# A change to a kernel

A Trainium2 kernel in raw Bass. Each change is traced through the code before it is run; then its result is given, and at the end why.

## The inputs

From the reference program:

~~~python
D_MODEL = 1024
BATCH = 1
SEQ = 256
DEPTH = 2
GRID_W = 64
CTX_LEN = 256
HEAD_DIM = 64
MIX_HEADS = D_MODEL // HEAD_DIM
A_Q_HEADS = MIX_HEADS // 2
A_KV_HEADS = A_Q_HEADS // 4
B_Q_HEADS = MIX_HEADS - A_Q_HEADS
B_KV_HEADS = B_Q_HEADS // 4
WINDOW = 128
BLOCK = 128
NA_ROWS = 8
NA_COLS = 16
NA_QCOLS = 16
NA_KCOLS = NA_QCOLS + NA_COLS
C_HEADS = D_MODEL // (2 * HEAD_DIM)
C_V_DIM = 2 * HEAD_DIM
D_FF = 4 * D_MODEL
ROPE_THETA = 10000.0
EPS = 1e-6
A_QW = A_Q_HEADS * HEAD_DIM
A_KVW = A_KV_HEADS * HEAD_DIM
B_QW = B_Q_HEADS * HEAD_DIM
B_KVW = B_KV_HEADS * HEAD_DIM
EVEN_WIDTHS = (A_QW, A_KVW, A_KVW, B_QW, B_KVW, B_KVW)
EVEN_IN = A_QW + 2 * A_KVW + B_QW + 2 * B_KVW
EVEN_OUT = A_QW + B_QW
C_QKW = C_HEADS * 2 * HEAD_DIM
C_VW = C_HEADS * C_V_DIM
ODD_IN = 2 * C_QKW + C_VW
A_HEADS = 6
A_NOPE = 64
A_ROPE = 32
A_V = 64
Q_LORA = 768
KV_LORA = 256
B_HEADS = 6
DILATED_PATTERNS = ((128, 1), (512, 4), (2048, 16))
C_HEADS_2 = 4
IDX_HEADS = 8
IDX_DIM = 64
def setup_inputs(seed=0):
    out = dict(first_inputs(seed))
    for name, value in second_inputs(seed + 1).items():
        if name != "x":
            out[name + "_2"] = value
    return out
def setup_inputs(seed=0):
    import zlib
    import numpy as np
    out = dict(_drawn_inputs(seed))
    spreads = {}
    factors = {'norm1_g': 5.11,
     'a_sink': 8.0,
     'b_rpb': 8.0,
     'lam_q1': 8.0,
     'lam_k1': 3.142,
     'lam_q2': 3.138,
     'subln_g': 6.192,
     'b_ada_2': 5.642,
     'q_norm_g_2': 8.0,
     'kv_norm_g_2': 8.0}
    for name, (base, spread) in spreads.items():
        noise = np.random.default_rng([zlib.crc32(name.encode()), seed]).standard_normal(out[name].shape)
        drawn = base * np.exp(spread * noise) if base else spread * noise
        out[name] = jnp.asarray(drawn.astype(out[name].dtype))
    for name, factor in factors.items():
        out[name] = (out[name] * factor).astype(out[name].dtype)
    return out
~~~

## The kernel

This version passes the check below. Parts that the changes do not touch are left out, as marked.

~~~python
import math
from contextlib import ExitStack
import concourse.bass as bass
import numpy as np
from concourse import mybir
F32 = mybir.dt.float32
F32R = mybir.dt.float32r
ALU = mybir.AluOpType
ACT = mybir.ActivationFunctionType
AX = mybir.AxisListType
P = 128
D = 1024
KT = D // P
N = 256
# ... lines 15 to 17 left out
ADA_N = 384
GROUP = 4 * ADA_N
QUARTERS = 4
# ... lines 21 to 25 left out
C_ID, C_ONE, C_RQ, C_RM = 0, 128, 256, 384
C_COS, C_SIN, C_COSM, C_SINM = 512, 768, 1024, 1280
C_WIN, C_NBR, C_CAU = 1536, 2048, 2560
# ... lines 29 to 34 left out
U_L0_OUT = L0_FM + 2
U_L0_MLP = U_L0_OUT + KT
MLP_UNITS = QUARTERS * 16
U_L1 = U_L0_MLP + MLP_UNITS
L1_FM = 16
U_L1_OUT = U_L1 + L1_FM + 8
U_L1_MLP = U_L1_OUT + KT
U_B2 = U_L1_MLP + MLP_UNITS
# ... lines 43 to 47 left out
def program(nc, wall, aall, const, prm, xin, rpb, ali, out):
    with ExitStack() as top:
# ... lines 50 to 52 left out
        def sem(name):
            if name not in sems:
                sems[name] = top.enter_context(nc.semaphore(name))
            return sems[name]
        ps = top.enter_context(nc.psum_tensor("ps", [P, 8, 512], F32))
        X = sb("X", [P, KT, 2 * N])
# ... lines 59 to 63 left out
        RS = sb("RS", [P, 512])
# ... lines 65 to 74 left out
        ones = cst[:, C_ONE:C_ONE + P]
        E = wk1[:, :, :].rearrange("p (g r) n -> p g r n", g=2)
        PT = wk2[:, :, :].rearrange("p (g r) n -> p g r n", g=2)
        SQ = wk1
        Y = wk2[:, 0:2, :]
        DG = RS[:, :].rearrange("p (g r n) -> p g r n", g=2, r=2)
        OS = RS[:, 0:N].rearrange("p (g n) -> p g n", g=2)
        DS = RS[:, N:2 * N].rearrange("p (g n) -> p g n", g=2)
# ... lines 83 to 93 left out
        s0 = ExitStack()
        Q0 = sb("Q0", [P, 8, 2 * N], F32, s0)
        K0 = sb("K0", [P, 2, 2, 2 * N], F32, s0)
        V0 = sb("V0", [P, 4, N], F32, s0)
        BI = sb("BI", [P, 2, 8, N], F32, s0)
        s0.close()
# ... lines 100 to 102 left out
        V1 = sb("V1", [P, 4, D], F32, s1)
# ... lines 104 to 115 left out
        GT = sb("GT", [P, KT, N], F32, b2)
# ... lines 117 to 122 left out
        MO = sb("MO", [P, 2, P], F32, b2)
        WI = sb("WI", [P, 2, 8], F32, b2)
        IX = sb("IX", [P, 384], F32, b2)
        M8 = sb("M8", [P, 16], F32, b2)
        PQ = sb("PQ", [P, 8, N], F32, b2)
        CQh = sb("CQh", [P, 8, N], F32R, b2)
        CQl = sb("CQl", [P, 8, N], F32R, b2)
# ... lines 130 to 141 stand in the diff
            return X[:, k, 0:T]
        def mod(scale_row, s, v, t0):
            return lambda k: SC[:, scale_row, k:k + 1], lambda k: adacol(s, v, t0 + k)
# ... lines 145 to 179 stand in the diff
            def __init__(self, T, rope, dst, rest=()):
                self.T, self.rope = T, rope
                self.dst = dst if isinstance(dst, list) else [(slice(0, dst.shape[0]), dst)]
                self.rest = rest
        class Proj:
            outs = 0
            ropes = 0
            def __init__(self, u0, tiles):
                self.u0, self.tiles = u0, tiles
                self.o0, self.r0 = Proj.outs, Proj.ropes
                Proj.outs += len(tiles)
                Proj.ropes += sum(t.rope is not None for t in tiles)
            def rope_index(self, i):
                return self.r0 + sum(t.rope is not None for t in self.tiles[:i])
# ... lines 194 to 218 left out
        p_a, p_b, V_B2, p_g, p_uq, p_uk, V_UV = [], [], [], [], [], [], []
        for l in range(2):
            u = U_B2 + l * B2_UNITS
            p_a.append(Proj(u, [Tile(256, None, PQ[:, i, :]) for i in range(8)] + [Tile(256, "m", KK[0:96, :])]))
# ... lines 223 to 234 left out
        class Job:
            def __init__(self, q, k, nk, bias, pre, post, v, dst, sink=None, diff=False, gate=None):
                self.q, self.k, self.nk, self.bias, self.pre, self.post = q, k, nk, bias, pre, post
                self.v, self.dst, self.sink, self.diff, self.gate = v, dst, sink, diff, gate
# ... lines 239 to 241 left out
        for kind in range(2):
            for i in range(4):
                for t in range(4):
# ... lines 245 to 251 left out
                    jobs.append(Job(
# ... lines 253 to 256 left out
                        dst=(Hh[:, 4 * kind + i, P * t:P * t + P], Hl[:, 4 * kind + i, P * t:P * t + P]),
                        sink=(2 * i if kind == 0 else None)))
        J_L0 = (0, len(jobs))
        for h in range(8):
            for t in range(2):
                jobs.append(Job(
# ... lines 263 to 265 left out
                    dst=(Hh[:, h, P * t:P * t + P], Hl[:, h, P * t:P * t + P]), diff=True))
        J_L1 = (J_L0[1], len(jobs))
        J_B2 = []
        for l in range(2):
            j0 = len(jobs)
            for i in range(3):
                for t in range(2):
                    jobs.append(Job(
# ... lines 274 to 278 left out
                        dst=(Gh[:, i, P * t:P * t + P], Gl[:, i, P * t:P * t + P]), gate=GT[:, i, P * t:P * t + P]))
            for i in range(3):
                for t in range(2):
                    jobs.append(Job(
# ... lines 283 to 286 left out
                        dst=(Gh[:, 3 + i, P * t:P * t + P], Gl[:, 3 + i, P * t:P * t + P]),
                        gate=GT[:, 3 + i, P * t:P * t + P]))
            for i in range(2):
                for t in range(2):
                    jobs.append(Job(
# ... lines 292 to 295 left out
                        dst=(Gh[:, 6 + i, P * t:P * t + P], Gl[:, 6 + i, P * t:P * t + P]),
                        gate=GT[:, 6 + i, P * t:P * t + P]))
            J_B2.append((j0, len(jobs)))
        GJOB = {g: n for n, g in enumerate(g for g in range(len(jobs)) if jobs[g].gate is not None)}
        HL = {}
        for g in range(len(jobs)):
# ... lines 302 to 308 stand in the diff
                if not isinstance(u, int) or u >= SLOTS:
                    sp.wait_ge(sem("w_lo"), u - (SLOTS - 1))
                src = wall[u] if isinstance(u, int) else wall[bass.ds(u, 1), :, :].rearrange("a p n -> p (a n)")
                sp.dma_start(raw[:, slot, :], src).then_inc(sem(f"w_landed{slot}"), 16)
            def ada_unit(a, slot):
                if not isinstance(a, int) or a >= ADA_SLOTS:
                    sp.wait_ge(sem("a_used"), a - (ADA_SLOTS - 1))
                src = aall[a] if isinstance(a, int) else aall[bass.ds(a, 1), :, :].rearrange("a p n -> p (a n)")
                sp.dma_start(aring[:, slot, :], src).then_inc(sem(f"a_landed{slot}"), 16)
            def mlp_loads(u0, a0):
                with sp.Fori(0, QUARTERS) as it:
                    for j in range(16):
                        weight(16 * it + (u0 + j), (u0 + j) % SLOTS)
                        if j % 2:
                            ada_unit(8 * it + (a0 + j // 2), (a0 + j // 2) % ADA_SLOTS)
# ... lines 324 to 327 left out
            sp.dma_start(X[:, :, :], xin).then_inc(sem("x_landed"), 16)
# ... lines 329 to 335 left out
            for u in range(SLOTS, U_L0_MLP):
# ... lines 337 to 341 left out
            mlp_loads(U_L0_MLP, 4 * KT)
            for u in range(U_L1, U_L1_MLP):
                weight(u, u % SLOTS)
            mlp_loads(U_L1_MLP, 8 * KT)
            for u in range(U_B2, UNITS):
                weight(u, u % SLOTS)
                if u == U_B2 + 8:
                    sp.wait_ge(sem("mlp_added"), 65)
# ... lines 350 to 353 left out
            sp.wait_ge(sem("modded"), norms["ln1"].t0 + 8)
            sp.dma_start(out, X[:, :, 0:N]).then_inc(sem("stored"), 16)
            sp.wait_ge(sem("stored"), 16)
        @block.scalar
        def _(act):
# ... lines 359 to 363 left out
            def ahead(u):
                if u + AHEAD < UNITS:
                    v = u + AHEAD
                    split_hi(v, v % SLOTS, v // SLOTS + 1)
            def ada_rows(g):
                act.wait_ge(sem("a_used"), 8 * g + 8)
# ... lines 370 to 383 stand in the diff
                    for c0, _, shift in n.streams:
                        c1 = min(c0 + N, n.T)
                        o, m = n.dst[0](k)[:, c0:c1], M[:, (n.t0 + k) % 2, c0:c1]
                        if n.keep or shift is None:
                            ins = act.activation(o, m, ACT.Copy)
# ... lines 389 to 391 left out
            def evac(pr, i):
                t, o = pr.tiles[i], pr.o0 + i
                act.wait_ge(sem("w_used"), pr.u0 + i + 1)
                bank = ps[:, o % 4, :]
                if t.rope is None:
                    for p, dst in t.dst:
                        ins = act.activation(dst, bank[p, 0:t.T], ACT.Copy)
                    ins.then_inc(sem("proj_out"), 1)
# ... lines 400 to 402 left out
                if r >= 2:
                    act.wait_ge(sem("rope_out"), r - 1)
                ins = act.activation(wk1[0:n, r % 2, 0:N], bank[0:n, 0:N], ACT.Copy)
                for p, dst in t.rest:
                    ins = act.activation(dst, bank[p, N:2 * N], ACT.Copy)
                ins.then_inc(sem("proj_out"), 1)
            def evac_v(u, o0, dsts):
                act.wait_ge(sem("w_used"), u + 1)
                for t, dst in enumerate(dsts):
                    act.activation(dst, ps[:, (o0 + t) % 4, 0:dst.shape[1]], ACT.Copy).then_inc(sem("proj_out"), 1)
            def attend(j0, j1):
                for s in range(j0, j1 + (6 if jobs[j0].diff else 4)):
                    if j0 <= s - 6 < j1 and jobs[s - 6].diff:
                        g = s - 6
                        act.wait_ge(sem("sub_tr"), g - j0 + 1)
                        act.activation(jobs[g].dst[0], ps[:, 5, 0:P], ACT.Identity, scale=SC[:, 12, 0:1])\
# ... lines 419 to 426 left out
                    if j0 <= s - 4 < j1:
                        g = s - 4
                        j = jobs[g]
                        if j.diff:
# ... lines 431 to 437 left out
                            act.activation(DS[:, g % 2, :], OS[:, g % 2, :], ACT.Square, accum_out=st[:, 11:12])\
                               .then_inc(sem("sub_sq"), 1)
                        elif j.gate is None:
                            act.wait_ge(sem("pv_done"), g + 1)
                            act.activation(j.dst[0], ps[:, 6 + g % 2, 0:P], ACT.Copy).then_inc(sem("o_hi"), 1)
                        else:
                            act.wait_ge(sem("o_m"), GJOB[g] + 1)
                            act.activation(j.dst[0], MO[:, g % 2, :], ACT.Copy).then_inc(sem("o_hi"), 1)
                    if s < j1:
# ... lines 447 to 450 left out
                        st = small[:, s % 4, :]
                        if j.sink is not None:
                            act.activation(st[:, 8:10], st[:, 8:10], ACT.Exp)
                        for r in range(2):
                            ins = act.activation(E[:, s % 2, r, 0:j.nk], ps[:, 2 * (s % 2) + r, 0:j.nk], ACT.Exp,
# ... lines 456 to 463 stand in the diff
                        if j < 8:
                            act.wait_ge(sem("w_used"), 16 * it + (u0 + j + 1))
                            act.wait_ge(sem("hid"), 8 * it + (h0 + j + 1))
# ... lines 467 to 473 stand in the diff
            for v in range(AHEAD):
                split_hi(v, v, 1)
            act.wait_ge(sem("lam_sum"), 1)
            act.activation(lam[:, 2:4], ps[:, 5, 0:2], ACT.Exp).then_inc(sem("lam_e"), 1)
            squares(norms["l0a"])
            for g in range(2):
                ada_rows(g)
            his(norms["l0a"])
            for i in range(L0_FM):
                ahead(U_L0 + i)
                evac(p_l0, i)
                if i == 5:
                    ada_rows(2)
            for h in range(2):
                ahead(U_L0 + L0_FM + h)
# ... lines 489 to 500 stand in the diff
                evac(p_l1, i)
            for c in range(4):
                u = U_L1 + L1_FM + 2 * c
                ahead(u)
# ... lines 505 to 516 stand in the diff
                for i in range(B2_FM1):
                    ahead(u0 + i)
                    evac(p_a[l], i)
                act.wait_ge(sem("rope_out"), p_a[l].r0 + 1)
                if l == 0:
# ... lines 522 to 525 left out
                squares(norms[f"q{l}"])
                squares(norms[f"kv{l}"])
                for i in range(4):
                    ahead(u0 + 9 + i)
                    evac(p_b[l], i)
                his(norms[f"q{l}"])
                for i in range(4, 7):
                    ahead(u0 + 9 + i)
                    evac(p_b[l], i)
                his(norms[f"kv{l}"])
                for i in range(7, B2_FM2):
                    ahead(u0 + 9 + i)
                    evac(p_b[l], i)
                for c in range(3):
                    u = u0 + 23 + 2 * c
                    ahead(u)
                    ahead(u + 1)
                    evac_v(u + 1, V_B2[l] + 2 * c + (8 if c else 0), [V2[:, t, N * c:N * c + N] for t in range(2)])
                    if c == 0:
                        act.wait_ge(sem("nlo"), norms[f"kv{l}"].h0 + 2)
                        for h in range(8):
                            act.wait_ge(sem("ix_ps"), 8 * l + h + 1)
                            act.activation(RI(h), ps[:, (O_IX[l] + h) % 4, 0:384], ACT.Relu, scale=0.125)\
                               .then_inc(sem("proj_out"), 1)
                for i in range(KT):
                    u = u0 + 29 + i
                    ahead(u)
                    act.wait_ge(sem("w_used"), u + 1)
                    bank = ps[:, (p_g[l].o0 + i) % 4, 0:N]
                    act.activation(PQ[:, i, :], bank, ACT.Tanh, scale=0.5)
                    act.activation(GT[:, i, :], bank, ACT.Copy, scale=0.5).then_inc(sem("proj_out"), 1)
                act.wait_ge(sem("ix_used"), 4 * (l + 1))
                for i in range(6):
                    ahead(u0 + 37 + i)
                    evac(p_uq[l], i)
                ahead(u0 + 43)
                act.wait_ge(sem("w_used"), u0 + 44)
                for i in range(3):
                    bank = ps[:, (p_uk[l] + i) % 4, 0:N]
                    act.activation(KA[0:64, 2 * i, :], bank[0:64, :], ACT.Copy)
                    act.activation(KA[0:64, 2 * i + 1, :], bank[64:128, :], ACT.Copy).then_inc(sem("proj_out"), 1)
                ahead(u0 + 44)
# ... lines 568 to 570 left out
                for i in range(KT):
                    ahead(u0 + 45 + i)
                squares(norms[f"ln{l}"])
# ... lines 574 to 576 left out
        def _(dve):
# ... lines 578 to 586 left out
            def ahead(u):
                if u + AHEAD < UNITS:
                    split_lo(u + AHEAD, (u + AHEAD) % SLOTS)
            def ada_cols(g, s, gl, vecs):
                dve.wait_ge(sem("ada_tr"), g + 1)
                src = ps[:, 7, 0:ADA_N].rearrange("p (c j r) -> p r j c", c=3, j=4)
                for v in vecs:
                    if isinstance(gl, int):
                        dst = ada[:, s, v, 12 * gl:12 * gl + 12]
                        bias = par[:, P_AB + 48 * s + 12 * gl:P_AB + 48 * s + 12 * gl + 12]
                    else:
                        dst = ada[:, s, v, bass.ds(12 * gl, 12)]
                        bias = par[:, bass.ds(12 * gl + (P_AB + 48 * s), 12)]
                    ins = dve.tensor_tensor(dst.rearrange("p (j c) -> p j c", j=4), src[:, v, :, :],
                                            bias.rearrange("p (j c) -> p j c", j=4), ALU.add)
                ins.then_inc(sem("ada_ready"), 1)
            def scale_row(row, s, v, t0, gain):
                src = ada[:, s, v, t0:t0 + 8]
                if gain is None:
                    link(dve.tensor_scalar(SC[:, row, :], src, 1.0, None, ALU.add))
# ... lines 607 to 613 stand in the diff
                dve.tensor_scalar(VR[:, 0, 0:n.T // P], VR[:, 0, 0:n.T // P], 1.0 / n.width, n.eps, ALU.mult, ALU.add)\
                   .then_inc(sem("var"), 1)
            def diagonals(n):
                dve.wait_ge(sem("rstd"), n.idx + 1)
                for t in range(n.T // P):
                    ins = dve.tensor_scalar(RS[:, P * t:P * t + P], ident, VR[:, 1, t:t + 1], None, ALU.mult)
                ins.then_inc(sem("diag"), 1)
            def modulate(n):
                root = ps[:, 7, :]
                def lo(k):
                    dve.wait_ge(sem("nhi"), n.h0 + k + 1)
                    m = M[:, (n.t0 + k) % 2, :]
                    for c0, _, shift in n.streams:
                        c1 = min(c0 + N, n.T)
                        h, o = n.dst[0](k)[:, c0:c1].bitcast(F32), n.dst[1](k)[:, c0:c1]
                        if n.keep or shift is None:
                            ins = dve.tensor_tensor(o, m[:, c0:c1], h, ALU.subtract)
                        else:
                            ins = dve.scalar_tensor_tensor(o, m[:, c0:c1], shift(k), h, ALU.add, ALU.subtract)
                    ins.then_inc(sem("nlo"), 1)
                dve.wait_ge(sem("spread"), n.idx + 1)
                for k in range(n.n):
                    t = n.t0 + k
                    if n.dst and n.h0 + k > 1:
                        dve.wait_ge(sem("nlo"), n.h0 + max(k - 1, 0))
                    src = n.src(k, n.T)
                    if n.keep:
                        x, g, b = n.keep[0](k), n.keep[1](k), n.keep[2]
                        ins = dve.scalar_tensor_tensor(x, src, g, root[:, 0:n.T], ALU.mult, ALU.mult)
                        if b is not None:
                            link(ins)
                            ins = dve.tensor_scalar(x, x, b(k), None, ALU.add)
                        if n.streams:
                            link(ins)
                            ins = dve.tensor_scalar(M[:, t % 2, 0:n.T], x, n.streams[0][1](k), n.streams[0][2](k),
                                                    ALU.mult, ALU.add)
                    else:
                        for c0, scale, _ in n.streams:
                            c1 = min(c0 + N, n.T)
                            ins = dve.scalar_tensor_tensor(M[:, t % 2, c0:c1], src[:, c0:c1], scale(k), root[:, c0:c1],
                                                           ALU.mult, ALU.mult)
                    ins.then_inc(sem("modded"), 1)
                    if n.dst and k:
                        lo(k - 1)
                if n.dst:
                    lo(n.n - 1)
            def rope(pr, i):
                t = pr.tiles[i]
# ... lines 662 to 664 left out
                if r >= 2:
                    dve.wait_ge(sem("rope_out"), r - 1)
                link(dve.tensor_tensor(wk1[0:n, 2 + r % 2, 0:N], wk1[0:n, r % 2, 0:N], cst[0:n, c:c + N], ALU.mult))
                link(dve.tensor_tensor(wk1[0:n, r % 2, 0:N], ps[0:n, 4 + r % 2, 0:N], cst[0:n, s:s + N], ALU.mult))
                for p, dst in t.dst:
                    ins = dve.tensor_tensor(dst, wk1[p, 2 + r % 2, 0:N], wk1[p, r % 2, 0:N], ALU.add)
                ins.then_inc(sem("rope_out"), 1)
            def steps(pr, lo, hi):
                for i in range(lo, hi):
                    ahead(pr.u0 + i)
                    if i and pr.tiles[i - 1].rope:
                        rope(pr, i - 1)
                if hi == len(pr.tiles) and pr.tiles[-1].rope:
                    rope(pr, hi - 1)
            def attend(j0, j1):
                for s in range(j0, j1 + (6 if jobs[j0].diff else 5)):
                    if j0 <= s - 6 < j1 and jobs[s - 6].diff:
                        g = s - 6
                        dve.wait_ge(sem("sub_hi"), g - j0 + 1)
                        dve.scalar_tensor_tensor(jobs[g].dst[1], ps[:, 5, 0:P], SC[:, 12, 0:1],
                                                 jobs[g].dst[0].bitcast(F32), ALU.mult, ALU.subtract)\
                           .then_inc(sem("sub_lo"), 1)
                    if j0 <= s - 5 < j1:
                        g = s - 5
                        j = jobs[g]
                        if not j.diff:
                            dve.wait_ge(sem("o_hi"), HL[g])
                            src = MO[:, g % 2, :] if j.gate is not None else ps[:, 6 + g % 2, 0:P]
                            dve.tensor_tensor(j.dst[1], src, j.dst[0].bitcast(F32), ALU.subtract)\
# ... lines 694 to 701 left out
                    if s < j1:
# ... lines 703 to 706 left out
                        if j.bias is not None:
                            nb = j.bias.shape[2]
                            w = ps[:, b0:b0 + 2, 0:nb]
                            if j.pre == 1.0:
                                link(dve.tensor_tensor(w, w, j.bias, ALU.add))
                            else:
                                link(dve.scalar_tensor_tensor(w, w, j.pre, j.bias, ALU.mult, ALU.add))
                        link(dve.tensor_reduce(st[:, 0:2], ps[:, b0:b0 + 2, 0:j.nk], AX.X, ALU.max))
# ... lines 715 to 722 left out
                    if j0 <= s - 1 < j1:
# ... lines 724 to 727 left out
                        if j.sink is not None:
                            link(dve.tensor_tensor(st[:, 4:6], st[:, 4:6], st[:, 8:10], ALU.add))
# ... lines 730 to 747 left out
            def index_heads(l, p):
                if p == 0:
                    dve.wait_ge(sem("proj_out"), O_IX[l])
                    link(dve.tensor_scalar(WI[:, :, :], V2[:, :, P:P + 8], 8 ** -0.5, None, ALU.mult))
                for h in (2 * p, 2 * p + 1):
                    dve.wait_ge(sem("proj_out"), O_IX[l] + h + 1)
                    for t in range(2):
                        sl = slice(KOFF[t], KOFF[t] + KLEN[t])
                        base = IX[:, sl] if h else cst[:, C_CAU + KOFF[t]:C_CAU + KOFF[t] + KLEN[t]]
# ... lines 757 to 772 left out
            def add_out(u0, o0, add):
                for i in range(KT):
                    ahead(u0 + i)
                    dve.wait_ge(sem("w_used"), u0 + i + 1)
                    add(i, ps[:, i % 4, :]).then_inc(sem("out_added"), 1)
            def gated(s, t0, T):
                def add(i, bank):
# ... lines 780 to 785 left out
            def mlp(u0, h0, T, s, g0, s_next, vecs):
                with dve.Fori(0, QUARTERS) as it:
                    def lo(j):
                        dve.wait_ge(sem("hid_h"), 8 * it + (h0 + j + 1))
                        dve.tensor_tensor(HIDl[:, j, 0:T], M[:, j % 2, 0:T], HIDh[:, j, 0:T].bitcast(F32),
                                          ALU.subtract).then_inc(sem("hid"), 1)
                    for j in range(16):
                        v = u0 + j + AHEAD
                        split_lo(16 * it + v, v % SLOTS)
                        if j < 8:
                            dve.wait_ge(sem("hid_r"), 8 * it + (h0 + j + 1))
                            dve.wait_ge(sem("hid"), 8 * it + (h0 + j + 1))
                            dve.tensor_tensor(M[:, j % 2, 0:T], Y[:, j % 2, 0:T], Y[:, j % 2, 0:T], ALU.mult)\
                               .then_inc(sem("hid_a"), 1)
                            dve.wait_ge(sem("hid_a"), 8 * it + (h0 + j + 1))
                            lo(j)
                        else:
                            i = j - 8
                            dve.wait_ge(sem("w_used"), 16 * it + (u0 + j + 1))
                            gated(s, 40, T)(i, ps[:, 2 + i % 2, :]).then_inc(sem("mlp_added"), 1)
                    ada_cols(1 * it + g0, s_next, it, vecs)
# ... lines 807 to 811 left out
            dve.memset(lam[:, 7:8], 0.0).then_inc(sem("mlp_added"), 1)
            dve.wait_ge(sem("silu_e"), 1)
            link(dve.tensor_scalar(stp[:, 1, :, :], stp[:, 0, :, :], 1.0, None, ALU.add))
# ... lines 815 to 825 left out
            link(dve.tensor_scalar(lam[:, 4:5], lam[:, 4:5], -LAM_INIT, None, ALU.add))
            variance(norms["l0a"])
            diagonals(norms["l0a"])
# ... lines 829 to 833 left out
            modulate(norms["l0a"])
# ... lines 835 to 837 left out
            for h in range(2):
                ahead(U_L0 + L0_FM + h)
# ... lines 840 to 843 left out
            add_out(U_L0_OUT, 0, gated(0, 16, 512))
            scale_row(2, 0, 0, 32, P_N2)
            scale_row(3, 0, 1, 32, P_N2)
            variance(norms["l0b"])
            diagonals(norms["l0b"])
            modulate(norms["l0b"])
            mlp(U_L0_MLP, 0, 512, 0, 4, 1, (0, 1))
# ... lines 851 to 854 left out
            variance(norms["l1a"])
            diagonals(norms["l1a"])
            modulate(norms["l1a"])
            steps(p_l1, 0, L1_FM)
            for v in range(8):
                ahead(U_L1 + L1_FM + v)
            attend(*J_L1)
            add_out(U_L1_OUT, 8, gated(1, 16, 256))
            variance(norms["l1b"])
            diagonals(norms["l1b"])
            modulate(norms["l1b"])
            mlp(U_L1_MLP, 32, 256, 1, 8, 2, (2,))
# ... lines 867 to 871 left out
            variance(norms["fin"])
            diagonals(norms["fin"])
            modulate(norms["fin"])
            for l in range(2):
                u0 = U_B2 + l * B2_UNITS
                steps(p_a[l], 0, B2_FM1)
# ... lines 878 to 888 left out
                for v in range(6):
                    ahead(u0 + 23 + v)
                    if v >= 2:
                        index_heads(l, v - 2)
                for i in range(KT):
                    ahead(u0 + 29 + i)
                    dve.wait_ge(sem("proj_out"), p_g[l].o0 + i + 1)
                    dve.scalar_tensor_tensor(GT[:, i, :], PQ[:, i, :], 1.0, GT[:, i, :], ALU.add, ALU.mult)
                    topk_round(l, i)
                steps(p_uq[l], 0, 6)
                ahead(u0 + 43)
                ahead(u0 + 44)
# ... lines 901 to 904 left out
                def add(i, bank, l=l):
                    x = X[:, i, 0:N]
                    link(dve.tensor_scalar(x, x, ALPHA, None, ALU.mult))
                    return dve.scalar_tensor_tensor(x, bank[:, 0:N], SC[:, 10 + l, i:i + 1], x, ALU.mult, ALU.add)
                add_out(u0 + 45, 16 + 8 * l, add)
                dve.wait_ge(sem("mean_sum"), l + 1)
                link(dve.tensor_scalar(RS[:, 0:N], ps[:, 7, 0:N], 1.0 / D, None, ALU.mult))
                for k in range(KT):
                    dve.tensor_tensor(X[:, k, 0:N], X[:, k, 0:N], RS[:, 0:N], ALU.subtract)\
                       .then_inc(sem("centred"), 1)
                variance(norms[f"ln{l}"])
                diagonals(norms[f"ln{l}"])
                modulate(norms[f"ln{l}"])
        @block.gpsimd
        def _(pool):
# ... lines 920 to 925 stand in the diff
                for g in range(j0, j1):
                    st = small[:, g % 4, :]
                    pool.wait_ge(sem("sub_sq"), g - j0 + 1)
                    pool.tensor_scalar(st[:, 12:13], st[:, 11:12], 1.0 / P, 1e-6, ALU.mult, ALU.add)\
                        .then_inc(sem("sub_var"), 1)
# ... lines 931 to 943 left out
            roots(norms["l0a"])
# ... lines 945 to 949 left out
            for t in range(2):
                ins = pool.tensor_tensor(BI[:, t, :, :], BI[:, t, :, :],
                                         cst[:, None, C_NBR + N * t:C_NBR + N * t + N].to_broadcast([P, 8, N]), ALU.add)
            ins.then_inc(sem("rpb_done"), 1)
            roots(norms["l0b"])
            roots(norms["l1a"])
            pool.wait_ge(sem("nlo"), norms["l1a"].h0 + 8)
# ... lines 957 to 959 left out
            roots(norms["l1b"])
            roots(norms["fin"])
            pool.wait_ge(sem("nlo"), norms["fin"].h0 + 8)
            zeros([lambda r: QZ[:, :, r, :], lambda r: KI[:, r, :]], "b2_zeros")
            pool.wait_ge(sem("b2_zeros"), 1)
            for l in range(2):
                pool.wait_ge(sem("rope_out"), p_a[l].r0 + 1)
                pool.tensor_copy(KA[64:96, :, :], KK[64:96, None, :].to_broadcast([32, 6, N])).then_inc(sem("kr_done"), 1)
                pool.wait_ge(sem("kr_done"), l + 1)
                roots(norms[f"q{l}"])
                roots(norms[f"kv{l}"])
                pool.wait_ge(sem("sel_done"), l + 1)
# ... lines 972 to 977 stand in the diff
            def mm3(o, a, b, first, last):
                pe.matmul(o, a[0], b[0], start=first, stop=False)
                pe.matmul(o, a[0], b[1], start=False, stop=False)
                return pe.matmul(o, a[1], b[0], start=False, stop=last)
            def wtile(slot, c0, n):
# ... lines 983 to 994 left out
                    pe.wait_ge(sem("ada_ready"), g)
                for c in range(3):
                    ins = pe.transpose(ps[:, 7, P * c:P * c + P], AR[:, P * c:P * c + P], ident)
                ins.then_inc(sem("ada_tr"), 1)
# ... lines 999 to 1009 stand in the diff
            def rot(pr, i):
                t = pr.tiles[i]
                if t.rope is None:
                    return
                r = pr.rope_index(i)
                n, c = (128, C_RQ) if t.rope == "q" else (96, C_RM)
                pe.wait_ge(sem("proj_out"), pr.o0 + i + 1)
                if r >= 2:
                    pe.wait_ge(sem("rope_out"), r - 1)
                pe.matmul(ps[0:n, 4 + r % 2, 0:N], cst[0:n, c:c + n], wk1[0:n, r % 2, 0:N], start=True, stop=True)\
                  .then_inc(sem("rope_rot"), 1)
            def project(pr, lo, hi, x, kts=KT, ready=None, after=None):
                for i in range(lo, hi):
                    u, o, t = pr.u0 + i, pr.o0 + i, pr.tiles[i]
                    pe.wait_ge(sem("w_lo"), u + 1)
                    if o >= 4:
                        pe.wait_ge(sem("proj_out"), o - 3)
                    for k in range(kts):
                        if i == 0 and ready is not None:
                            pe.wait_ge(sem("nlo"), ready + k + 1)
# ... lines 1030 to 1036 left out
                if hi == len(pr.tiles):
                    rot(pr, hi - 1)
            def values(u, o0, toks, x, after=None):
                for half in range(2):
                    pe.wait_ge(sem("w_lo"), u + half + 1)
                    for t in range(toks):
                        o = o0 + t
                        if half == 0:
                            pe.wait_ge(sem("proj_out"), o - 3)
# ... lines 1046 to 1053 left out
            def attend(j0, j1):
                for s in range(j0, j1 + (5 if jobs[j0].diff else 3)):
# ... lines 1056 to 1078 left out
                    if j0 <= s - 3 < j1:
# ... lines 1080 to 1084 left out
                        if g - 2 >= j0:
                            if j.diff:
                                pe.wait_ge(sem("sub_sq"), g - 2 - J_L1[0] + 1)
                            elif j.gate is None:
# ... lines 1089 to 1110 left out
            def project_out(u0, o0, T, x):
                for i in range(KT):
                    u = u0 + i
                    pe.wait_ge(sem("w_lo"), u + 1)
                    if i >= 4:
                        pe.wait_ge(sem("out_added"), o0 + i - 3)
# ... lines 1117 to 1120 left out
            def mlp(u0, h0, T, ready, a0, g0):
                for k in range(KT):
                    pe.wait_ge(sem("nlo"), ready + k + 1)
                with pe.Fori(0, QUARTERS) as it:
                    for j in range(16):
                        pe.wait_ge(sem("w_lo"), 16 * it + (u0 + j + 1))
                        i = j % 8
                        if j < 8:
                            if j >= 2:
                                pe.wait_ge(sem("hid"), 8 * it + (2 + h0 + j - 1))
                        elif i >= 2:
                            pe.wait_ge(sem("mlp_added"), 8 * it + (1 + h0 + i - 1))
                        else:
                            pe.wait_ge(sem("mlp_added"), 8 * it + (1 + h0))
                        for k in range(KT):
                            if j == 8:
                                pe.wait_ge(sem("hid"), 8 * it + (2 + h0 + k + 1))
                            b = ((Hh, Hl) if j < 8 else (HIDh, HIDl))
                            ins = mm3(ps[:, 2 * (j // 8) + j % 2, 0:T], wtile((u0 + j) % SLOTS, P * k, P),
                                      (b[0][:, k, 0:T], b[1][:, k, 0:T]), k == 0, k == KT - 1)
                        ins.then_inc(sem("w_used"), 1)
                        if j % 2:
                            a = a0 + j // 2
                            ada_mm(None, j // 2, a % ADA_SLOTS, 2 * it + (a // ADA_SLOTS + 1), 1 * it + g0)
                    ada_turn(1 * it + g0)
# ... lines 1146 to 1152 left out
            pe.matmul(ps[:, 5, 0:2], ones, lam[:, 0:2], start=True, stop=True).then_inc(sem("lam_sum"), 1)
            sums(norms["l0a"])
# ... lines 1155 to 1161 left out
            spread(norms["l0a"])
# ... lines 1163 to 1167 left out
            project(p_l0, 0, L0_FM, Hx, ready=norms["l0a"].h0, after=ada_between)
            values(U_L0 + L0_FM, V_L0, 4, Hx, after=lambda h: ada_between(L0_FM + h))
            ada_turn(3)
            pe.wait_ge(sem("proj_out"), V_L0 + 4)
            pe.wait_ge(sem("rope_out"), 5)
# ... lines 1173 to 1176 left out
            project_out(U_L0_OUT, 0, 512, Hx)
            sums(norms["l0b"])
            spread(norms["l0b"])
            mlp(U_L0_MLP, 0, 512, norms["l0b"].h0, 4 * KT, 4)
            pe.wait_ge(sem("ada_ready"), 8)
            sums(norms["l1a"])
            spread(norms["l1a"])
            project(p_l1, 0, L1_FM, Hx, ready=norms["l1a"].h0)
            for c in range(4):
                values(U_L1 + L1_FM + 2 * c, V_L1 + 4 * c, 4, Hx)
            pe.wait_ge(sem("proj_out"), V_L1 + 16)
            pe.wait_ge(sem("rope_out"), p_l1.r0 + 16)
# ... lines 1189 to 1191 left out
            project_out(U_L1_OUT, 8, 256, Hx)
            sums(norms["l1b"])
            spread(norms["l1b"])
            mlp(U_L1_MLP, 32, 256, norms["l1b"].h0, 8 * KT, 8)
            pe.wait_ge(sem("ada_ready"), 12)
            sums(norms["fin"])
            spread(norms["fin"])
            for l in range(2):
                u0 = U_B2 + l * B2_UNITS
                project(p_a[l], 0, B2_FM1, Gx, ready=norms["fin" if l == 0 else "ln0"].h0)
# ... lines 1202 to 1204 left out
                spread(norms[f"q{l}"])
# ... lines 1206 to 1208 left out
                spread(norms[f"kv{l}"])
# ... lines 1210 to 1212 left out
                for h in range(8):
                    o = O_IX[l] + h
                    pe.wait_ge(sem("proj_out"), o - 3)
# ... lines 1216 to 1221 left out
                project(p_uq[l], 0, 6, Cx, kts=6, ready=norms[f"q{l}"].h0)
                pe.wait_ge(sem("nlo"), norms[f"kv{l}"].h0 + 2)
                u = u0 + 43
                pe.wait_ge(sem("w_lo"), u + 1)
                for m in range(3):
                    o = p_uk[l] + m
                    pe.wait_ge(sem("proj_out"), o - 3)
# ... lines 1229 to 1234 left out
                for t in range(2):
                    o = V_UV[l] + t
                    pe.wait_ge(sem("proj_out"), o - 3)
                    for k in range(2):
                        ins = mm3(ps[:, o % 4, 0:384], (Cx[0](6 + k)[:, P * t:P * t + P], Cx[1](6 + k)[:, P * t:P * t + P]),
                                  wtile(u % SLOTS, 384 * k, 384), k == 0, k == 1)
                ins.then_inc(sem("w_used"), 1)
                pe.wait_ge(sem("proj_out"), V_UV[l] + 2)
                pe.wait_ge(sem("rope_out"), p_uq[l].r0 + 6)
                pe.wait_ge(sem("kr_done"), l + 1)
# ... lines 1245 to 1254 stand in the diff
    k, n = w.shape
    u = w.reshape(k // P, P, n // P, P).transpose(2, 1, 0, 3).reshape(n // P, P, k)
    return np.concatenate([u, np.zeros((n // P, P, 1024 - k), w.dtype)], axis=2) if k < 1024 else u
def value_units(w):
    c = w.shape[1] // N
    return w.reshape(2, 4, P, c, N).transpose(3, 0, 2, 1, 4).reshape(2 * c, P, 1024)
def mlp_units(w1, w2):
    parts = []
    for q in range(QUARTERS):
# ... lines 1264 to 1355 left out
def kernel(**inputs):
# ... lines 1357 to 1374 left out
    return r.results[0]["out"].transpose(2, 1, 0).reshape(1, N, D)
~~~

## The check

Each version is built for the chip and then run in the instruction-level simulator with its race detector on. The run must end, and the outputs must be finite and agree with the reference within bounds. A version can fail by a data race, a semaphore race, a deadlock, NaN or inf, wrong values, a read of memory that it has not written, or a refusal by the build. The simulator fills memory that was never written with NaN and refuses most reads of bytes that still belong to an earlier tile.

## Change 1, to the kernel above

~~~diff
--- before.py
+++ after.py
@@ -130,12 +130,14 @@
         b2.close()
         KOFF, KLEN = (0, P), (P, 2 * P)
         class Norm:
-            def __init__(self, src, n, T, width, streams, dst, eps=1e-6, keep=None, ready=()):
+            def __init__(self, src, n, T, width, streams, dst, eps=1e-6, keep=None, ready=None,
+                         direct=False):
                 self.src, self.n, self.T, self.width, self.eps = src, n, T, width, eps
                 self.streams = streams
                 self.dst = dst
                 self.keep = keep
                 self.ready = ready
+                self.direct = direct
         def adacol(s, v, t):
             return ada[:, s, v, t:t + 1]
         def xt(k, T):
@@ -145,35 +147,39 @@
         Hd = (lambda k: Hh[:, k, :], lambda k: Hl[:, k, :])
         Hdx = (lambda k: Hh[:, k, 0:N], lambda k: Hl[:, k, 0:N])
         Gd = (lambda k: Gh[:, k, :], lambda k: Gl[:, k, :])
-        x_in = [("x_landed", 16)]
+        def counted(name, base):
+            return lambda k: [(name, base + k + 1)]
         norms = {}
-        norms["l0a"] = Norm(xt, 8, 512, D, [(0, *mod(0, 0, 0, 0)), (N, *mod(1, 0, 1, 0))], Hd, ready=x_in)
+        norms["l0a"] = Norm(xt, 8, 512, D, [(0, *mod(0, 0, 0, 0)), (N, *mod(1, 0, 1, 0))], Hd, direct=True,
+                            ready=lambda k: [("x_landed", 16)])
         norms["l0b"] = Norm(xt, 8, 512, D, [(0, *mod(2, 0, 0, 24)), (N, *mod(3, 0, 1, 24))], Hd,
-                            ready=[("out_added", 8)])
+                            ready=counted("out_added", 0))
         norms["l1a"] = Norm(xt, 8, 512, D, [(0, *mod(4, 1, 0, 0)), (N, *mod(5, 1, 1, 0))], Hd,
-                            ready=[("mlp_added", 33)])
-        norms["l1b"] = Norm(xt, 8, 256, D, [(0, *mod(6, 1, 0, 24))], Hdx, ready=[("out_added", 16)])
-        norms["fin"] = Norm(xt, 8, 256, D, [(0, *mod(8, 2, 2, 0))], Gd, ready=[("mlp_added", 65)],
+                            ready=counted("mlp_added", 25))
+        norms["l1b"] = Norm(xt, 8, 256, D, [(0, *mod(6, 1, 0, 24))], Hdx, ready=counted("out_added", 8))
+        norms["fin"] = Norm(xt, 8, 256, D, [(0, *mod(8, 2, 2, 0))], Gd, ready=counted("mlp_added", 57),
                             keep=(lambda k: X[:, k, 0:N], lambda k: par[:, P_FIN + k:P_FIN + k + 1], None))
         for l in range(2):
             norms[f"q{l}"] = Norm(lambda k, T: PQ[:, k, 0:T], 6, 256, 768,
                                   [(0, lambda k, l=l: par[:, P_QN + 6 * l + k:P_QN + 6 * l + k + 1], None)],
                                   (lambda k: CQh[:, k, :], lambda k: CQl[:, k, :]),
-                                  ready=[])
+                                  ready=lambda k: [])
             norms[f"kv{l}"] = Norm(lambda k, T: PQ[:, 6 + k, 0:T], 2, 256, 256,
                                    [(0, lambda k, l=l: par[:, P_KVN + 2 * l + k:P_KVN + 2 * l + k + 1], None)],
                                    (lambda k: CQh[:, 6 + k, :], lambda k: CQl[:, 6 + k, :]),
-                                   ready=[])
+                                   ready=lambda k: [])
             norms[f"ln{l}"] = Norm(xt, 8, 256, D, [(0, *mod(9, 2, 2, 24))] if l == 0 else [],
-                                   Gd if l == 0 else None, eps=1e-5, ready=[("centred", 8 * (l + 1))],
+                                   Gd if l == 0 else None, eps=1e-5, ready=counted("centred", 8 * l), direct=True,
                                    keep=(lambda k: X[:, k, 0:N],
                                          lambda k, l=l: par[:, P_LNG + 8 * l + k:P_LNG + 8 * l + k + 1],
                                          lambda k, l=l: par[:, P_LNB + 8 * l + k:P_LNB + 8 * l + k + 1]))
         order = ["l0a", "l0b", "l1a", "l1b", "fin", "q0", "kv0", "ln0", "q1", "kv1", "ln1"]
-        tiles = split_tiles = 0
+        tiles = split_tiles = added = 0
         for idx, name in enumerate(order):
             n = norms[name]
             n.t0, n.h0, n.idx = tiles, split_tiles, idx
+            n.s0 = added
+            added += not n.direct
             tiles += n.n
             split_tiles += n.n if n.dst else 0
         class Tile:
@@ -302,7 +308,7 @@
             HL[g] = sum(1 for j in jobs[:g + 1] if not j.diff)
         block = top.enter_context(nc.Block())
         for l in range(2):
-            norms[f"q{l}"].ready = [("proj_out", p_a[l].o0 + 9), ("rope_out", p_a[l].r0 + 1)]
+            norms[f"q{l}"].ready = lambda k, l=l: [("proj_out", p_a[l].o0 + 9), ("rope_out", p_a[l].r0 + 1)]
         @block.sync
         def _(sp):
             def weight(u, slot):
@@ -370,14 +376,16 @@
                 if not isinstance(g, int) or g:
                     act.wait_ge(sem("ada_tr"), g)
                 act.activation(AR[:, :], ps[:, 6, 0:ADA_N], ACT.Copy).then_inc(sem("ar_ready"), 1)
+            def square(n, k):
+                for name, value in n.ready(k):
+                    act.wait_ge(sem(name), value)
+                t = n.t0 + k
+                if t >= 4:
+                    act.wait_ge(sem("sq_used"), t - 3)
+                act.activation(SQ[:, t % 4, 0:n.T], n.src(k, n.T), ACT.Square).then_inc(sem("sq"), 1)
             def squares(n):
-                for name, value in n.ready:
-                    act.wait_ge(sem(name), value)
                 for k in range(n.n):
-                    t = n.t0 + k
-                    if t >= 4:
-                        act.wait_ge(sem("ss"), t - 3)
-                    act.activation(SQ[:, t % 4, 0:n.T], n.src(k, n.T), ACT.Square).then_inc(sem("sq"), 1)
+                    square(n, k)
             def his(n):
                 for k in range(n.n):
                     act.wait_ge(sem("modded"), n.t0 + k + 1)
@@ -456,8 +464,8 @@
                                                  bias=st[:, 2 + r:3 + r], scale=j.post,
                                                  accum_out=st[:, 4 + r:5 + r])
                         ins.then_inc(sem("x_done"), 1)
-            def mlp(u0, h0, T, g0):
-                with act.Fori(0, QUARTERS) as it:
+            def mlp(u0, h0, T, g0, n):
+                def quarter(it, last=None):
                     for j in range(16):
                         v = u0 + j + AHEAD
                         split_hi(16 * it + v, v % SLOTS, 4 * it + (v // SLOTS + 1))
@@ -467,7 +475,20 @@
                             act.activation(Y[:, j % 2, 0:T], ps[:, j % 2, 0:T], ACT.Relu).then_inc(sem("hid_r"), 1)
                             act.wait_ge(sem("hid_r"), 8 * it + (h0 + j + 1))
                             act.activation(HIDh[:, j, 0:T], Y[:, j % 2, 0:T], ACT.Square).then_inc(sem("hid_h"), 1)
+                        elif last and j > 8:
+                            square(last, j - 9)
+                    if last:
+                        square(last, 7)
                     ada_rows(1 * it + g0)
+                with act.Fori(0, QUARTERS - 1) as it:
+                    quarter(it)
+                quarter(QUARTERS - 1, n)
+            def out_proj(u0, n):
+                for i in range(KT):
+                    ahead(u0 + i)
+                    if i:
+                        square(n, i - 1)
+                square(n, KT - 1)
             act.wait_ge(sem("par_landed"), 16)
             act.activation(stp[:, 0, :, :], par[:, P_CV:P_CV + 24].rearrange("p (k v) -> p k v", v=3), ACT.Exp,
                            scale=-1.0).then_inc(sem("silu_e"), 1)
@@ -489,12 +510,9 @@
             evac_v(U_L0 + L0_FM + 1, V_L0, [V0[:, t, :] for t in range(4)])
             ada_rows(3)
             attend(*J_L0)
-            for i in range(KT):
-                ahead(U_L0_OUT + i)
-            squares(norms["l0b"])
+            out_proj(U_L0_OUT, norms["l0b"])
             his(norms["l0b"])
-            mlp(U_L0_MLP, 0, 512, 4)
-            squares(norms["l1a"])
+            mlp(U_L0_MLP, 0, 512, 4, norms["l1a"])
             his(norms["l1a"])
             for i in range(L1_FM):
                 ahead(U_L1 + i)
@@ -505,12 +523,9 @@
                 ahead(u + 1)
                 evac_v(u + 1, V_L1 + 4 * c, [V1[:, t, N * c:N * c + N] for t in range(4)])
             attend(*J_L1)
-            for i in range(KT):
-                ahead(U_L1_OUT + i)
-            squares(norms["l1b"])
+            out_proj(U_L1_OUT, norms["l1b"])
             his(norms["l1b"])
-            mlp(U_L1_MLP, 32, 256, 8)
-            squares(norms["fin"])
+            mlp(U_L1_MLP, 32, 256, 8, norms["fin"])
             his(norms["fin"])
             for l in range(2):
                 u0 = U_B2 + l * B2_UNITS
@@ -607,7 +622,10 @@
                 else:
                     link(dve.scalar_tensor_tensor(SC[:, row, :], src, 1.0, par[:, gain:gain + 8], ALU.add, ALU.mult))
             def variance(n):
-                dve.wait_ge(sem("ss"), n.t0 + n.n)
+                if n.direct:
+                    dve.wait_ge(sem("sq_used"), n.t0 + n.n)
+                else:
+                    dve.wait_ge(sem("ss"), n.s0 + 1)
                 for t in range(n.T // P):
                     link(dve.tensor_tensor_reduce(RS[:, P * t:P * t + P], ps[:, 7, P * t:P * t + P], ident, 1.0, 0.0,
                                                   ALU.mult, ALU.add, VR[:, 0, t:t + 1]))
@@ -920,6 +938,15 @@
             def root(dst, src, T):
                 return pool.tensor_tensor(dst, src, mhalf[:, 0:1].to_broadcast([P, T]), ALU.pow)
             def roots(n):
+                if not n.direct:
+                    acc = RS[:, 0:n.T]
+                    for k in range(1, n.n):
+                        t = n.t0 + k
+                        pool.wait_ge(sem("sq"), t + 1)
+                        prev = acc if k > 1 else SQ[:, n.t0 % 4, 0:n.T]
+                        pool.tensor_tensor(acc, prev, SQ[:, t % 4, 0:n.T], ALU.add)\
+                            .then_inc(sem("sq_used"), 2 if k == 1 else 1)
+                        pool.wait_ge(sem("sq_used"), t + 1)
                 pool.wait_ge(sem("var"), n.idx + 1)
                 root(VR[:, 1, 0:n.T // P], VR[:, 0, 0:n.T // P], n.T // P).then_inc(sem("rstd"), 1)
             def sub_roots(j0, j1):
@@ -972,6 +999,11 @@
                 pool.wait_ge(sem("ali_landed"), 16 * (l + 1))
                 pool.tensor_tensor(AL[:, 6:10, :], AL[:, 6:10, :], SEL[:, None, :].to_broadcast([P, 4, 384]), ALU.add)\
                     .then_inc(sem("sb_done"), 1)
+                for k in range(1, KT):
+                    pool.wait_ge(sem("out_added"), 16 + 8 * l + k + 1)
+                    prev = RS[:, 0:N] if k > 1 else X[:, 0, 0:N]
+                    pool.tensor_tensor(RS[:, 0:N], prev, X[:, k, 0:N], ALU.add).then_inc(sem("tile_summed"), 1)
+                    pool.wait_ge(sem("tile_summed"), 7 * l + k)
                 roots(norms[f"ln{l}"])
         @block.tensor
         def _(pe):
@@ -999,11 +1031,15 @@
             def sums(n):
                 if n.idx:
                     pe.wait_ge(sem("modded"), n.t0)
+                if not n.direct:
+                    pe.wait_ge(sem("sq_used"), n.t0 + n.n)
+                    pe.matmul(ps[:, 7, 0:n.T], ones, RS[:, 0:n.T], start=True, stop=True).then_inc(sem("ss"), 1)
+                    return
                 for k in range(n.n):
                     t = n.t0 + k
                     pe.wait_ge(sem("sq"), t + 1)
                     pe.matmul(ps[:, 7, 0:n.T], ones, SQ[:, t % 4, 0:n.T], start=(k == 0), stop=(k == n.n - 1))\
-                      .then_inc(sem("ss"), 1)
+                      .then_inc(sem("sq_used"), 1)
             def spread(n):
                 pe.wait_ge(sem("diag"), n.idx + 1)
                 pe.matmul(ps[:, 7, 0:n.T], ones, RS[:, 0:n.T], start=True, stop=True).then_inc(sem("spread"), 1)
@@ -1245,10 +1281,8 @@
                 attend(*J_B2[l])
                 pe.wait_ge(sem("o_lo"), HL[J_B2[l][1] - 1])
                 project_out(u0 + 45, 16 + 8 * l, 256, Gx)
-                for k in range(KT):
-                    pe.wait_ge(sem("out_added"), 16 + 8 * l + k + 1)
-                    ins = pe.matmul(ps[:, 7, 0:N], ones, X[:, k, 0:N], start=(k == 0), stop=(k == KT - 1))
-                ins.then_inc(sem("mean_sum"), 1)
+                pe.wait_ge(sem("tile_summed"), 7 * (l + 1))
+                pe.matmul(ps[:, 7, 0:N], ones, RS[:, 0:N], start=True, stop=True).then_inc(sem("mean_sum"), 1)
                 sums(norms[f"ln{l}"])
                 spread(norms[f"ln{l}"])
 def feature_units(w):
~~~

### Trace

1. The hunks in order:
   - `Norm` gets `direct`, and `ready` becomes a callable of k.
   - `counted` gives per-tile thresholds on `out_added`, `mlp_added` and `centred`. Only l0a and ln0/ln1 are direct.
   - A running `s0` counts the non-direct norms.
   - The `ready` of q becomes a lambda.
   - ACT `square` handles one tile and waits `sq_used` in place of `ss`.
   - ACT `mlp` runs three looped quarters and one unrolled, with squares interleaved. `out_proj` interleaves squares with `ahead`.
   - DVE `variance` waits `sq_used` (direct) or `ss` at `s0 + 1`.
   - Pool `roots` accumulates SQ slots into `RS[:, 0:T]`, incrementing `sq_used`.
   - Pool sums the eight X tiles into `RS[:, 0:N]`, incrementing `tile_summed`.
   - PE `sums` makes one matmul from RS into bank 7 and increments `ss`, or eight with `sq_used` for a direct norm.
   - The mean becomes one matmul from RS.

2. Numbering. From `order`, t0 is l0a 0, l0b 8, l1a 16, l1b 24, fin 32, q0 40, kv0 46, ln0 48, q1 56, kv1 62, ln1 64. Non-direct s0 is l0b 0, l1a 1, l1b 2, fin 3, q0 4, kv0 5, q1 6, kv1 7. Each non-direct norm adds one `ss`, so the wait for `s0 + 1` counts right.

3. Do the `sq_used` totals hold?
   - Pool at l0b: k=1 adds 2, taking 8 to 10; k=2 gives 11; k=7 gives 16. `pool.wait_ge(sem("sq_used"), t + 1)` at k=1 has t=9 and waits 10.
   - For kv0 the only trip is k=1, 46 to 48.
   - PE adds one per tile for l0a (0 to 8) and ln0 (48 to 56).
   - The two incrementers stay apart. After l0a, DVE waits 8, then `var` lets the pool go on. Before ln0, PE `sums(kv0)` waits 48. These counts agree.

4. Slot reuse. ACT at t=12 waits `sq_used` 9, and the pool's first increment already stands at 10 with slots 0 and 1 consumed. At t=46 (slot 2, earlier t=42) it waits 43, which the pool reaches on finishing t=42. No slot is overwritten early.

5. Per-tile `ready` values. `mlp_added` starts at 1 from the memset and gains 8 a quarter, so it is 25 before the last quarter of the first MLP. `counted("mlp_added", 25)` waits 26+k, the k-th addition of the last quarter. The second MLP starts its last quarter at 57 and waits 58+k. `out_added` bases 0 and 8 match `add_out`. `square(last, j - 9)` for j=9..15 covers tiles 0..6, and tile 7 follows the loop. `out_proj` likewise calls `ahead(u0 + i)` before the square for tile i-1, so ACT has issued the next unit's split before it waits; no cycle appears.

6. SQ against the attention buffer. E and SQ are both wk1. The first l0b square waits `out_added` 1, which needs PE's first output projection, placed after attention. Y in the MLP is wk2, so the interleaved squares do not meet it.

7. RS as accumulator for l0b, l1a, l1b and fin. Could the pool write RS while a previous norm's diagonals are still in use?
   - For l1a the pool waits `sq` 18. ACT made those squares after `mlp_added` 26, which DVE raises after PE matmuls that follow `spread(norms["l0b"])`. The spread read is behind it.
   - For l1b the chain is `out_added` 9 and on, after attention, so OS and DG are finished too.
   - For fin it is `mlp_added` 58.
   - Inside one norm, `variance` writes its products into RS only after `ss`, raised by the matmul that read the sum. Diagonals follow `rstd`. All of these are ordered.

8. The same question for q and kv, which run back to back. The pool's lines are `roots(norms[f"q{l}"])` and then directly `roots(norms[f"kv{l}"])`. ACT's are `squares(norms[f"q{l}"])` and then `squares(norms[f"kv{l}"])`. At l=0:
   - kv0's `ready` is `lambda k: []`. ACT at t=46 and t=47 waits only `sq_used` 43 and 44, values the pool reaches halfway through q0. So `sq` reaches 48 without waiting for any later step of q0.
   - The pool finishes q0's sum at `sq_used` 46, PE multiplies it and raises `ss` to 5, DVE raises `var`, and the pool writes `VR[:, 1, ...]` and increments `rstd`.
   - The pool's next instruction is the wait for `sq` 48, which may already be met, and then `pool.tensor_tensor(acc, prev, SQ[:, t % 4, 0:n.T], ALU.add)` with acc = `RS[:, 0:256]`.
   - On that same `rstd`, DVE runs `diagonals(norms["q0"])`: `dve.tensor_scalar(RS[:, P * t:P * t + P], ident, VR[:, 1, t:t + 1], ...)`, t=0,1, the same 256 columns. PE `spread` then reads `RS[:, 0:256]` after `diag`.

9. Is there a wait that orders the pool's kv0 write after q0's `diag` or `spread`? `roots` is printed whole: before the first add there is only `sq`. `sq` comes from ACT, whose kv squares precede `his(norms["q0"])`, the ACT step that waits `modded`. Nothing the pool waits on derives from `diag`, `spread` or `modded` of q0. So the pool's write is unordered with DVE's write and with PE's read of RS. The engines run independently and meet only through semaphores, as the Trainium skill's architecture page states.

10. The opposite order hurts as well. PE `sums(norms["kv0"])` waits `modded` 46 and `sq_used` 48, then reads RS. If DVE's diagonals landed after the pool's sum, PE would total the diagonals, giving a wrong variance. The old version kept kv's squares in SQ until PE summed them, so RS had no such second writer. No deadlock results: every wait here is met in either order.

11. The mean hunk. The pool's trips k=1..7 wait `out_added` 18..24 at l=0 and `tile_summed` 1..7; l=1 gives 8..14. PE waits 7 or 14. DVE overwrites RS only after `mean_sum`. X is centred after that matmul, and the pool's reads of X came before it through `tile_summed`. Direct ln0 squares wait `centred` 1 and on, which follow DVE's read of bank 7. This closes.

12. Weighing. Operands are legal: the pool touches SBUF only and PE writes bank 7. Counts, slots and the four big norms hold. The fault is RS shared by kv's early accumulation and q's diagonals, in both l=0 and l=1. The missing order is present on every schedule, and the detector should flag it at q0/kv0, before wrong values reach the output check. The forecast is a data race on RS.

Verdict before the run: it fails with a data race (chance of passing: 4 in 100).

### Result

The version failed with a data race.

~~~text
RaceCondition: Single-core race (core 0)
WRITE(RS) without proper synchronization with prior op WRITE(RS) which is Pool instruction #106, but this WRITE is only synchronized with Pool instructions through #105.
Prior Instruction I-6909 :  PL TensorTensor out=[dt.float32@RS_set:[[512, 128], [1, 256]]] in=[dt.float32@wk1_set+1024:[[2048, 128], [1, 256]], dt.float32@wk1_set+1536:[[2048, 128], [1, 256]]] op=AluOpType.add  update:S[sq_used]+=2
Current Instruction I-5274 : DVE TensorScalarPtr wait:S[rstd]>=6 out=[dt.float32@RS_set:[[512, 128], [1, 128]]] in=[dt.float32@cst_set:[[2944, 128], [1, 128]], dt.float32@VR_set+4:[[8, 128], [1, 1]]] op0=AluOpType.mult reverse0=False op1=AluOpType.bypass reverse1=False apply_transpose=False is_tensor_scalar_addr=False is_scalar_tensor_tensor=False is_tensor_tensor_scan=False negate_second_output=False 
~~~

## Trying a fix

Step 8 found it. The Pool add with `S[sq_used]+=2` reads wk1+1024 and +1536, slots 2 and 3: kv0's t=46 and 47. The DVE write waits `S[rstd]>=6`, so it is `diagonals(norms["q0"])`. The pool's sum needs q0's spread behind it; one wait in `roots` covers both layers.

~~~diff
--- before.py
+++ after.py
@@ -941,4 +941,5 @@
                 if not n.direct:
                     acc = RS[:, 0:n.T]
+                    pool.wait_ge(sem("spread"), n.idx)
                     for k in range(1, n.n):
                         t = n.t0 + k
~~~

PE raises `spread` once per norm in the order of `idx`, so kv0 waits for 6, q0's matmul that read RS after `diag`. This puts both q0 accesses before the pool's first add. PE `sums` of kv already waits `modded` 46, behind that spread, and ACT's kv squares need only counts from q0, so no cycle should arise. SQ reads still end before the `sums` matmul. The remaining risk is a second fault near left-out lines. Chance of passing: 87 in 100.

The patched version passed the check.

The pass confirms that q0's diagonals and spread are ordered before kv0's first add; the patched version was not run on a chip. This is a cure: the wait stands for the missing order. It gives up the overlap of kv's one-add sum with q's diagonals and spread. The same line covers layer 1 through q1 and kv1, and the printed code shows no other place to mend. No run tested the mean hunk alone.

## Why change 1 failed

The deciding rule, that engines order their accesses to shared bytes only through semaphores, is in the Trainium skill's architecture page.

In the version before, `roots` never wrote `RS`. The squares of kv stayed in `SQ` until PE summed them, and PE did so only after its wait for `modded` 46.

A chip would likely be harmed, with sums and diagonals overwriting each other (not run).

The trace in hindsight. Steps 8 and 9 decided it, and both hold: they name the pair of accesses and show that the pool waits on `sq` alone.

Step 7's claim for l1b that attention's uses of `RS` are finished leans partly on left-out attention lines. In the patched version the added line makes l1b wait only for 3 spreads, the last of them l1a's, which comes before attention, so that path still rests on the same `out_added` chain. The pass also fits steps 3 to 5 and 11, which found the counts, the slots and the mean hunk sound.

To carry over. When a reduction moves to another engine and accumulates in a buffer that later stages of the same norm also write, check two norms run back to back: the second norm's first write must be ordered after the first norm's last access to that buffer, by a wait of its own or through a chain of other waits.
